# A change to a kernel

A Trainium2 kernel in Tile. Each change is traced through the code before it is run; then its result is given, and at the end why.

## The inputs

From the reference program:

~~~python
D_MODEL = 1024
BATCH = 1
SEQ = 128
DEPTH = 2
DEC_BATCH = 1
DEC_SEQ = 512
PAST_LEN = 128
GRID_W = 64
N_HEADS = 8
KV_HEADS = 2
HEAD_DIM = 64
Q_GROUP = N_HEADS // KV_HEADS
ATTN_WIDTH = N_HEADS * HEAD_DIM
KV_WIDTH = KV_HEADS * HEAD_DIM
WINDOW = 128
BLOCK = 128
AXIS_ROT = HEAD_DIM // 2
ROPE_BASE = 10000.0
LRU_WIDTH = 512
LRU_BLOCKS = 8
LRU_BW = LRU_WIDTH // LRU_BLOCKS
LRU_C = 8.0
CONV_W = 4
CONV_LEFT = 2
FOURIER_WIDTH = 512
FOURIER_GROUPS = 4
FOURIER_GW = FOURIER_WIDTH // FOURIER_GROUPS
D_FF = 2816
N_BRANCH = 3
N_SUB = 3
EPS = 1e-6
NEG = -1e30
IN_WIDTH = ATTN_WIDTH + 2 * KV_WIDTH + 2 * LRU_WIDTH + FOURIER_WIDTH
SPLITS = [ATTN_WIDTH,
          ATTN_WIDTH + KV_WIDTH,
          ATTN_WIDTH + 2 * KV_WIDTH,
          ATTN_WIDTH + 2 * KV_WIDTH + LRU_WIDTH,
          ATTN_WIDTH + 2 * KV_WIDTH + 2 * LRU_WIDTH]
kernel_name = "hybrid_diffusion_prefix_step"
f32 = jnp.float32
~~~

The reference program's inputs, by name, type and shape:

~~~text
x_prompt: float32 [1, 128, 1024]
x_sample: float32 [1, 512, 1024]
c: float32 [1, 1024]
cache_k: float32 [1, 2, 128, 2, 64]
cache_v: float32 [1, 2, 128, 2, 64]
state_lru: float32 [1, 2, 2, 512]
c_ctx: float32 [1024]
w_ada: float32 [2, 1024, 9216]
b_ada: float32 [2, 9216]
norm_w: float32 [2, 3, 1024]
final_norm_w: float32 [1024]
ffn1_wg: float32 [2, 1024, 2816]
ffn1_wu: float32 [2, 1024, 2816]
ffn1_wd: float32 [2, 2816, 1024]
ffn2_wg: float32 [2, 1024, 2816]
ffn2_wu: float32 [2, 1024, 2816]
ffn2_wd: float32 [2, 2816, 1024]
w_in: float32 [2, 1024, 2304]
w_branch_gate: float32 [2, 1024, 3072]
b_branch_gate: float32 [2, 3072]
attn_sink: float32 [2, 8]
w_attn_out: float32 [2, 512, 1024]
conv_w: float32 [2, 4, 512]
conv_b: float32 [2, 512]
lru_wa: float32 [2, 2, 8, 64, 64]
lru_ba: float32 [2, 2, 512]
lru_wi: float32 [2, 2, 8, 64, 64]
lru_bi: float32 [2, 2, 512]
lru_lambda: float32 [2, 2, 512]
w_lru_out: float32 [2, 512, 1024]
w_fourier_out: float32 [2, 512, 1024]
w_o: float32 [2, 1024, 1024]
~~~

## The kernel

This version passes the check below. Parts that the changes do not touch are left out, as marked.

~~~python
from collections import deque
from itertools import chain
import numpy as np
import concourse.bacc as bacc
import concourse.bass as bass
import concourse.tile as tile
from concourse import mybir
from concourse.bass_utils import run_bass_kernel_spmd
F32 = mybir.dt.float32
F32R = mybir.dt.float32r
BF = mybir.dt.bfloat16
AF = mybir.ActivationFunctionType
OP = mybir.AluOpType
AX = mybir.AxisListType
D, DEPTH, SEQ, LS, T, HT = 1024, 2, 128, 512, 640, 320
NK = 8
THIRDS = [(0, 6), (6, 8), (14, 8)]
EPS = 1e-6
XW, CW = 648, 644
PIECES = {0: [(0, 128, 0), (128, 320, 1)], 1: [(320, 640, 1)]}
SEGS = ((0, 0, 128), (131, 128, 512))
_SM = {}
def _sm_layout():
    n = 0
    for name, w in (("bada", DEPTH * 72), ("nw", DEPTH * 24), ("fnw", 8), ("gb", DEPTH * 24), ("cw", DEPTH * 16),
                    ("cb", DEPTH * 4), ("ba", DEPTH * 8), ("bi", DEPTH * 8), ("lam", DEPTH * 8), ("st", DEPTH * 8),
                    ("cT", 16), ("sink", DEPTH * 8)):
        _SM[name] = n
        n += w
    return n
NSM = _sm_layout()
ON_PE = ("PP", "PP", "PV", "PV", "PV", "PV", "PV", "PV")
CVD = 2
WARM = (20, 13, 1, 1, 8)
ON_POOL = (0, 4)
LAST_AT = 1
PUMPS = (0, 3)
AHEAD = 4
FILL = 32
NGATE = 2
LAG = (0, 0, 2, 4)
PAIRS = [k for j in range(4) for k in (j, j + 4)]
NTMP = 4
LRU_AT = {"a": {0: 0, 4: 1}, "f": {2: 2, 5: 3}, "r": {}}
WA = [f"WA{i}" for i in range(8)]
MM = 0.147
PROD = 12 * MM
COST = {512: 0.65, 640: 0.78, 1024: 1.22, "sums": 1.3}
def classical(l, s):
    return 6 if (l, s) == (0, 0) else 4
# ... lines 51 to 90 left out
PLAN = _plan()
second = lambda key: key[:3] + (key[3] + 1,)
LOADS = [x for kind, key, w in PLAN for x in ([(key, w)] if kind == "c" else [(key, w), (second(key), w)])]
STORED = [k for k, _ in LOADS if k[1] != "ft"]
WROW = {k: i for i, k in enumerate(STORED)}
NPE_ADA = 16
class Core:
    def __init__(self, tc, pools, io):
        self.tc, self.nc, self.io = tc, tc.nc, io
        self.sb, self.ps, self.dr = pools
# ... lines 101 to 113 left out
        self.paced, self.gen, self.t4, self.bg2 = False, None, None, deque()
        self.t4_ok = False
        self.bg, self.credit = deque(), 0.0
    def t(self, tag, shape, dt=F32, name="t"):
        self.uid += 1
        return self.sb.tile(shape, dt, name=f"{name}_{self.uid}", tag=tag)
    def tmp2(self, dt=F32):
        self.ntmp += 1
        self.odd = None
        return self.t(f"tmp{self.ntmp % NTMP}", [128, 2 * HT], dt, "tmp")
    def tmp(self, w=HT):
        if self.odd is not None:
            t, self.odd = self.odd, None
            return t[:, HT:HT + w]
        t = self.tmp2()
        self.odd = t
        return t[:, :w]
    def pair(self, d):
        t = self.t(f"X{d // 2}", [128, 2, T], F32, "x")
        return [t[:, 0, :], t[:, 1, :]]
    def pump(self, n=99, loads=99):
        nc = self.nc
        while self.n_dma < len(LOADS) and loads:
            if len(self.raw_free) <= (max(0, self.ada_max - len(self.ada_ready)) if self.ada else 0):
                break
            loads -= 1
            key, w = LOADS[self.n_dma]
            tag = self.raw_free.pop(0)
            r = self.t(tag, [128, 1032], F32, "raw")
            self.raw[key] = (r, tag)
            src = self.io["ft"] if key[1] == "ft" else self.io["w"][WROW[key], :, :w]
            nc.sync.dma_start(r[:, :w], src)
            self.n_dma += 1
        self.steps(n)
    def steps(self, n):
        while n > 0 and self.n_split < len(PLAN):
            kind, key, w = PLAN[self.n_split]
            if not (self.one(key, w) if kind == "c" else self.operand(key)):
                return
            self.n_done += 1
            n -= 1
    def arena_for(self, key, name):
        a = self.place(key)
        if a is None:
            return None
        self.free_arenas.remove(a)
        self.arena[name] = a
        return self.t(a, [128, 2, 1032], F32R, "w")
    def one(self, key, w):
        nc = self.nc
        if key not in self.raw:
            return False
        t = self.arena_for(key, key)
# ... lines 167 to 177 left out
        def low():
            nc.vector.tensor_tensor(t[:, 1, :w], r[:, :w], t[:, 0, :w].bitcast(F32), op=OP.subtract)
            self.w[key] = t
            self.raw_free.append(tag)
            self.pump(0)
# ... lines 183 to 189 left out
    def add_low(self, t, src, w):
        self.nc.scalar.activation(t[:, 1, :w], src[:, :w], AF.Copy, scale=-1.0)
        self.nc.gpsimd.dma_start(t[:, 1, :w].bitcast(F32), src[:, :w], accum_op=OP.add)
    def operand(self, key):
        nc = self.nc
        k2 = second(key)
        if self.later is not None or key not in self.raw or self.step and k2 not in self.raw:
            return False
        r0, tag0 = self.raw[key]
        r1, tag1 = self.raw[k2] if self.step else (None, None)
        L, R = slice(0, 512), slice(512, 1024)
        tt = nc.vector.tensor_tensor
        def split(name, src, w=1024, tag=()):
            if name == "e":
                a = next((a for a in ("WE0", "WE1") if a not in self.arena.values()), None)
                if a is None:
                    return False
# ... lines 207 to 217 left out
            def low():
                tt(t[:, 1, :w], src, t[:, 0, :w].bitcast(F32), op=OP.subtract)
                self.w[key, name] = t
                self.raw_free.extend(tag)
            self.bg.append((COST[w], low))
            return True
        if self.step == 0:
            if not split("a", r0[:, :1024]):
                return False
        elif self.step == 1:
            if not split("e", r1[:, R], 512):
                return False
        elif self.step == 2:
            if (key, "e") not in self.w:
                return False
            tt(r1[:, R], r1[:, L], r1[:, R], op=OP.add)
            tt(r1[:, L], r0[:, L], r1[:, L], op=OP.subtract)
        elif self.step == 3:
            if (key, "a") not in self.w:
                return False
            tt(r0[:, L], r1[:, R], r0[:, L], op=OP.subtract)
            tt(r0[:, R], r0[:, R], r0[:, L], op=OP.subtract)
        elif self.step == 4:
            if not split("c", r1[:, :1024]):
                return False
        else:
            if not split("b", r0[:, :1024], tag=(tag0, tag1)):
                return False
            del self.raw[key], self.raw[k2]
# ... lines 247 to 251 left out
    def place(self, key):
# ... lines 253 to 264 left out
        if s == "q":
            free.sort(key=lambda a: a not in WA[4:7])
        elif s == 2:
            free.sort(key=lambda a: a in WA[:4])
        return free[0] if free else None
    def get(self, key):
        while key not in self.w:
            if self.bg and (key in self.arena or self.operand_blocked()):
                self.work()
                continue
            if self.later and key in self.arena:
                self.later.popleft()()
                continue
            n = self.n_done
            self.pump(1)
            assert self.n_done > n, (key, self.free_arenas, self.arena)
        return self.w[key]
    def work(self):
        c, f = self.bg.popleft()
        self.credit -= c
        f()
    def slot(self, cost, time=PROD, ada=0, early=0):
        self.paced = True
        self.nslot += 1
        self.credit = min(self.credit + time - cost, time)
        for _ in range(len(self.bg)):
            if self.credit < self.bg[0][0] / 2:
                break
            self.work()
        def mod(n):
            if n:
                self.ada_load()
            while n > 0 and self.credit > 0 and not self.bg and self.ada_ready and self.ada_slot[0] + 1 < self.nslot:
                self.ada_step(1)
                self.credit -= 2 * COST[1024]
                n -= 1
        mod(early)
        if self.t4 and self.credit > -PROD and next(self.t4, None):
            self.credit -= 1.35
        more = True
        while more:
            more = False
            while time > 2 * PROD and self.bg and self.credit > 0:
                self.work()
            if self.gen and self.credit > 0:
                more = next(self.gen)
                if not more:
                    if self.t4_ok:
                        self.t4 = self.gen
                    self.gen = None
                self.credit -= 1.35
            if len(self.bg) < 3:
                n = self.n_done
                s = self.n_split < len(PLAN) and PLAN[self.n_split][0] == "s" and self.step in (2, 3)
                if s and self.credit < COST["sums"] / 2:
                    continue
                self.pump(1)
                if self.n_done > n:
                    more = True
                    if s:
                        self.credit -= COST["sums"]
        while self.t4 and self.credit > 0.4:
            if next(self.t4, None) is None:
                self.t4 = None
            self.credit -= 1.35
        while self.bg2 and self.credit > self.bg2[0][0] / 2:
            self.work2()
        mod(ada)
        self.paced = False
    def work2(self):
        c, f = self.bg2.popleft()
        self.credit -= c
        f()
    def last_steps(self, sums):
        self.t4_ok = True
        if not self.gen:
            self.t4 = sums
    def flush(self):
        if self.gen:
            while next(self.gen):
                pass
            self.t4, self.gen = self.gen, None
    def operand_blocked(self):
        if self.n_split == len(PLAN) or PLAN[self.n_split][0] == "c":
            return False
        key = PLAN[self.n_split][1]
        return self.step in (2, 3) and (key, "  ea"[self.step]) not in self.w
    def clear(self):
        while self.bg:
            self.work()
        while self.bg2:
            self.work2()
    def done(self, key):
        del self.w[key]
        a = self.arena.pop(key)
        if not a.startswith("WE"):
            self.free_arenas.append(a)
    def mm3(self, out, wt, c0, x, first, last):
        mm = self.nc.tensor.matmul
        wh, wl = wt[:, 0, c0:c0 + 128], wt[:, 1, c0:c0 + 128]
        mm(out, wh, x[0], start=first, stop=False)
        mm(out, wh, x[1], start=False, stop=False)
        mm(out, wl, x[0], start=False, stop=last)
    def banks(self, n):
        out = [self.ring[(self.nring + i) % len(self.ring)] for i in range(n)]
        self.nring = (self.nring + n) % len(self.ring)
        return out
    def use_banks(self, ring):
        if sorted(ring) != sorted(self.ring):
            self.ring, self.nring = list(ring), 0
    def gemm(self, key, n, rhs, half, c0=0, bank=None, stop=True, more=None):
        wt = self.get(key)
        o = more
        if more is None:
            o = self.bank[self.banks(1)[0] if bank is None else bank][:, :HT]
        for k in range(n) if more is None else (n - 2, n - 1):
            hi, lo = rhs(k)
            s = slice(half * HT, half * HT + HT)
            self.mm3(o, wt, c0 + k * 128, (hi[:, s], lo[:, s]), k == 0, stop and k == n - 1)
        return o
# ... lines 385 to 409 left out
    def hr(self, k):
        return self.hh[k], self.hl[k]
    def gemm_h(self, key, half, bank=None):
        return self.gemm(key, NK, self.hr, half, bank=bank)
    def mod(self, l, i, ty, cond, d):
        return self.mods[:, l, ty, cond, i * 8 + d:i * 8 + d + 1]
    def small(self, name, c, n=1):
        b = _SM[name] + c
        return self.sm[:, b:b + n]
    def queue_ada(self, l, i, types):
        for ty in types:
            for d in range(8):
                self.ada.append((l, i, ty, d))
    def ada_load(self):
        while self.ada and self.raw_free and len(self.ada_ready) < self.ada_max:
            l, i, ty, d = self.ada.pop(0)
            tag = self.raw_free.pop(0)
            r = self.t(tag, [128, 1032], F32, "ra")[:, :D]
            self.nc.sync.dma_start(r, self.io["ada"][l * 72 + (i * 3 + ty) * 8 + d])
            self.ada_ready.append((l, i, ty, d, r, tag))
            self.ada_slot.append(self.nslot)
    def ada_step(self, n):
        for _ in range(n):
            self.ada_load()
            if not self.ada_ready:
                return
            l, i, ty, d, r, tag = self.ada_ready.pop(0)
# ... lines 437 to 446 left out
    def ada_try(self):
        self.nslot += 1
        if self.ada_ready and self.ada_slot[0] + 2 < self.nslot:
            self.ada_step(1)
        else:
            self.ada_load()
    def ada_until(self, l, i, ty):
        while any(a[:3] == (l, i, ty) for a in self.ada) or any(a[:3] == (l, i, ty) for a in self.ada_ready):
            self.ada_max = max(1, self.ada_max)
            self.ada_step(1)
    def fin_ada(self, l, i, ty, d0, n):
        nc = self.nc
        j = (i * 3 + ty) * 8 + d0
        for c in range(2):
            m = self.mods[:, l, ty, c, i * 8 + d0:i * 8 + d0 + n]
            b = self.small("bada", l * 72 + j, n)
            nc.vector.tensor_tensor(m, m, b, op=OP.add)
            if ty == 1:
                nc.vector.scalar_tensor_tensor(m, m, 1.0, self.small("nw", l * 24 + i * 8 + d0, n),
                                               op0=OP.add, op1=OP.mult)
            elif ty == 2:
                nc.vector.tensor_scalar(m, m, 0.5, None, op0=OP.mult)
    def stats(self, d, half, late=False):
        nc = self.nc
        s = slice(half * HT, half * HT + HT)
        if d == 0:
            nc.scalar.activation(self.acc[half], self.x[d][:, s], AF.Square)
            return None
        q = self.tmp()
        nc.scalar.activation(q, self.x[d][:, s], AF.Square)
        add = lambda: nc.vector.tensor_tensor(self.acc[half], self.acc[half], q, op=OP.add)
        if late:
            return add
        add()
    def accsplit(self, half):
        nc = self.nc
        t = self.tmp2(F32R)
        self.ahi, self.alo = t[:, :HT], t[:, HT:]
        nc.scalar.activation(self.ahi, self.acc[half], AF.Copy)
        nc.vector.tensor_tensor(self.alo, self.acc[half], self.ahi.bitcast(F32), op=OP.subtract)
    def ones_mm(self):
        mm = self.nc.tensor.matmul
        o = self.bank[self.banks(1)[0]][:, :HT]
        mm(o, self.ones, self.ahi, start=True, stop=False)
        mm(o, self.ones, self.alo, start=False, stop=True)
        return o
    def post(self, *sums):
        nc = self.nc
        ms, r0, r1, r2 = ([self.tmp() for _ in sums] for _ in range(4))
        each = [(j, half, o) for j, (half, o) in enumerate(sums)]
        for j, half, o in each:
            nc.vector.tensor_scalar(ms[j], o, 1.0 / D, EPS, op0=OP.mult, op1=OP.add)
        for j, half, o in each:
            nc.scalar.activation(r0[j], o, AF.Abs_reciprocal_sqrt, scale=1.0 / D, bias=self.eps)
        for j, half, o in each:
            nc.vector.tensor_tensor(r1[j], r0[j], r0[j], op=OP.mult)
# ... lines 503 to 506 left out
    def hmake(self, l, i, half, ks, pumps=(), low1=None, at={}):
# ... lines 508 to 513 left out
        def pre(j):
            k, half = todo[j]
            hx[j] = self.tmp()
            nc.gpsimd.tensor_tensor(hx[j], self.x[k][:, sl(half)], self.rstd[half], op=OP.mult)
        def high(j):
            k, half = todo[j]
            h = hx[j]
            for a, b, c in PIECES[half]:
                p = h[:, a - half * HT:b - half * HT]
                if c == 0:
                    nc.scalar.activation(p, p, AF.Identity, bias=self.mod(l, i, 0, c, k), scale=self.mod(l, i, 1, c, k))
                else:
                    nc.vector.tensor_scalar(p, p, self.mod(l, i, 1, c, k), self.mod(l, i, 0, c, k),
                                            op0=OP.mult, op1=OP.add)
            nc.scalar.activation(self.hh[k][:, sl(half)], h, AF.Copy)
        def low(j):
            k, half = todo[j]
            e = low1 if low1 and half else nc.vector
            e.tensor_tensor(self.hl[k][:, sl(half)], hx[j], self.hh[k][:, sl(half)].bitcast(F32), op=OP.subtract)
# ... lines 533 to 550 left out
    def yout(self, half, ks):
        nc = self.nc
        for k in ks:
            y = self.tmp()
            s = slice(half * HT, half * HT + HT)
            nc.vector.scalar_tensor_tensor(y, self.x[k][:, s], self.small("fnw", k), self.rstd[half],
                                           op0=OP.mult, op1=OP.mult)
            nc.sync.dma_start(self.io["y"][k, :, s], y)
    def xadd(self, l, i, d, half, o):
        nc = self.nc
        for a, b, c in PIECES[half]:
            nc.vector.scalar_tensor_tensor(self.x[d][:, a:b], o[:, a - half * HT:b - half * HT],
                                           self.mod(l, i, 2, c, d), self.x[d][:, a:b], op0=OP.mult, op1=OP.add)
    def tail(self, l, i, key, n, rhs, ahead):
        nc = self.nc
# ... lines 566 to 574 left out
        def prod(d, half):
            o = self.gemm(key(d), n, rhs, half, more=lead.get((d, half)))
            if half == 1:
                self.done(key(d))
            return o
        def evac(d, half, o):
            self.xadd(l, i, d, half, o)
            self.stats(d, half)
        def unit(d, half):
            evac(d, half, prod(d, half))
        def h(half, ks):
            if fin:
                self.yout(half, ks)
            else:
                self.hmake(nxt[0], nxt[1], half, ks, PUMPS)
# ... lines 590 to 596 left out
        for d in range(8 - ahead):
            unit(d, 1)
            if d == 0:
                self.ada_try()
                for ty in (0, 1):
                    if not fin:
                        self.ada_until(*nxt, ty)
                self.ada_max = 0
# ... lines 605 to 616 left out
        at = {}
        def begin(j, d, o):
            self.xadd(l, i, d, 1, o)
            at.setdefault(j + 1, []).insert(0, self.stats(d, 1, True))
# ... lines 621 to 628 left out
    def finish(self, l, i, last):
# ... lines 630 to 634 left out
        def square(d):
            qs.append(self.tmp())
            nc.scalar.activation(qs[-1], x[d], AF.Square)
        def scale(d):
            nc.scalar.activation(x[d], x[d], AF.Copy, scale=self.small("fnw", d))
        add = lambda: nc.vector.tensor_tensor(self.acc[1], self.acc[1], qs.pop(0), op=OP.add)
        for d in range(8 - len(last)):
            scale(d)
        for n, (d, o) in enumerate(last):
            if d == 7:
                add()
            self.xadd(l, i, d, 1, o)
            if d == 7:
                self.accsplit(1)
            square(d)
            if 0 < n and d < 7:
                add()
        o = self.bank[self.banks(1)[0]][:, :HT]
        mm(o, self.ones, self.ahi, start=True, stop=False)
        mm(o, self.ones, self.alo, start=False, stop=False)
        mm(o, self.ones.bitcast(F32), qs[0], start=False, stop=True)
        self.post((1, o))
        for d in range(8 - len(last), 8):
            scale(d)
        for d in range(8):
            y = self.tmp()
            e = nc.gpsimd if d in ON_POOL else nc.vector
            e.tensor_tensor(y, x[d], self.rstd[1], op=OP.mult)
            (nc.scalar if d in ON_POOL else nc.sync).dma_start(self.io["y"][d, :, s], y)
    def group(self, keys, half, order=range(NK), lag=(0, 0), mid=None):
        wts = {}
        os = [self.bank[b][:, :HT] for b in self.banks(len(keys))]
        s = slice(half * HT, half * HT + HT)
        for step in range(NK + max(lag)):
            if step == NK - 2 and mid:
                mid()
            for n, (key, o) in enumerate(zip(keys, os)):
                i = step - lag[n]
                if 0 <= i < NK:
                    if i == 0:
                        wts[n] = self.get(key)
                    k = order[i]
                    self.mm3(o, wts[n], k * 128, (self.hh[k][:, s], self.hl[k][:, s]), i == 0, i == NK - 1)
        if half == 1:
            for k in keys:
                self.done(k)
        return os
    def second_half(self, l, i):
        nc = self.nc
        for ty in (0, 1):
            self.ada_until(l, i, ty)
        self.whole()
        s = slice(HT, 2 * HT)
        order = PAIRS
        def mul(k):
            nc.vector.tensor_tensor(self.xf[k], self.x[k][:, s], self.rstd[1], op=OP.mult)
            nc.scalar.activation(self.xf[k], self.xf[k], AF.Identity, bias=self.mod(l, i, 0, 1, k),
                                 scale=self.mod(l, i, 1, 1, k))
            nc.scalar.activation(self.hh[k][:, s], self.xf[k], AF.Copy)
        def low(k):
            nc.vector.tensor_tensor(self.hl[k][:, s], self.xf[k], self.hh[k][:, s].bitcast(F32), op=OP.subtract)
        for n in range(8 + 2):
            if n < 8:
                mul(order[n])
            if n >= 2:
                low(order[n - 2])
    def whole(self):
        t = [self.t(f"RA{6 + n}", [128, 2 * XW], F32, "xf") for n in range(2)]
        self.xf = [t[k // 4][:, k % 4 * HT:k % 4 * HT + HT] for k in range(8)]
    def sums(self, again):
        nc = self.nc
        tt = nc.vector.tensor_tensor
        f = lambda x: x.bitcast(F32)
        h0, h1 = slice(0, HT), slice(HT, 2 * HT)
        if again:
            self.whole()
            for k in (0, 4, 1, 5, 2, 6, 3, 7):
                tt(self.xf[k], f(self.hh[k][:, h1]), f(self.hl[k][:, h1]), op=OP.add)
                if k >= 4:
                    yield True
        self.T = {}
        def split(dst, src):
            nc.scalar.activation(dst[0], src, AF.Copy)
            return lambda: tt(dst[1], src, f(dst[0]), op=OP.subtract)
        lows = []
        for j, a in enumerate(WA[4:]):
            while a not in self.free_arenas:
                yield True
            self.free_arenas.remove(a)
            x = self.t(a, [128, 3, 2, HT], F32R, "T")
            for n in range(3):
                self.T[n + 1, j] = x[:, n, 0, :], x[:, n, 1, :]
            x12, x22 = self.xf[j], self.xf[j + 4]
            t1 = self.tmp()
            tt(t1, x12, f(self.hh[j][:, h0]), op=OP.subtract)
            tt(t1, t1, f(self.hl[j][:, h0]), op=OP.subtract)
            new = [split(self.T[1, j], t1)]
            yield True
            tt(x12, x22, x12, op=OP.subtract)
            new.append(split(self.T[3, j], x12))
            tt(x22, x22, t1, op=OP.subtract)
            new.append(split(self.T[2, j], x22))
            yield True
            for z in lows:
                z()
            lows = new
            yield True
        for z in lows:
            z()
        yield True
        yield False
        lows = []
        for j in range(4):
            x22 = self.xf[j + 4]
            tt(x22, f(self.hh[j + 4][:, h0]), x22, op=OP.subtract)
            tt(x22, x22, f(self.hl[j + 4][:, h0]), op=OP.add)
            dst = self.hh[j][:, h1], self.hl[j][:, h1]
            new = split(dst, self.xf[j + 4])
            for z in lows:
                z()
            lows = [new]
            yield True
        lows[0]()
    def ffn(self, l, i, first=None):
        nc = self.nc
        hid = {}
        sums = None
        self.t4_ok = False
        def hidden(f):
            r = f - f0
            if r not in hid:
                hid[r] = self.t(f"RA{r}", [128, 2, XW], F32R, "hid")
            return hid[r]
        def evac(f, half, og, ou, pump=1):
            h = hidden(f)
            s = slice(half * HT, half * HT + HT)
            sg, hd = self.tmp(), self.tmp()
            nc.scalar.activation(sg, og, AF.Silu)
            nc.vector.tensor_tensor(hd, ou, sg, op=OP.mult)
            nc.scalar.activation(h[:, 0, s], hd, AF.Copy)
            low = lambda: nc.vector.tensor_tensor(h[:, 1, s], hd, h[:, 0, s].bitcast(F32), op=OP.subtract)
            if pump is None:
                self.bg.appendleft((0.47, low))
                return
            self.pump(pump)
            low()
        def unit(f, ada=0, early=0):
            og = [self.gemm_h((l, i, "g", f), half) for half in (1, 0)]
            self.done((l, i, "g", f))
            self.slot(0.0, 6 * NK * MM, ada, early)
            for half in (1, 0):
                ou = self.gemm_h((l, i, "u", f), half)
                if half == 0:
                    self.done((l, i, "u", f))
                elif f == classical(l, i) - 1:
                    self.last_steps(sums)
                evac(f, half, og[1 - half], ou, None)
                self.slot(0.5, 3 * NK * MM, ada * half, early * half)
        def pair(f):
# ... lines 794 to 797 left out
            def finish(n):
                tt(up[n], up[n], gate[n], op=OP.mult)
                h = hidden(f + n)
                nc.scalar.activation(h[:, 0, :T], up[n], AF.Copy)
                self.bg2.append((COST[T], lambda: tt(h[:, 1, :T], up[n], h[:, 0, :T].bitcast(F32), op=OP.subtract)))
            def posts(x, isup):
                U, V = x[0][:, hi], x[1][:, hi]
                def p0(o):
                    nc.scalar.activation(U, o[0], AF.Copy)
                    side(0.0)
                def p1(o):
                    tt(U, U, o[1], op=OP.add)
                    side(0.47)
                def p2(o):
                    tt(V, U, o[2], op=OP.add)
                    side(0.47)
                def p3(o):
                    tt(V, V, o[3], op=OP.add)
                    side(0.47, ada=1)
                def p4(o):
                    nc.scalar.activation(x[0][:, lo], o[0], AF.Copy if isup else AF.Silu)
                    side(0.0)
                def p5(o):
                    tt(x[1][:, lo], U, o[2], op=OP.add)
                    if isup:
                        finish(1)
                    else:
                        nc.scalar.activation(x[1], x[1], AF.Silu)
                    side(0.47 + COST[T] * isup)
                def p6(o):
                    tt(U, U, o[3], op=OP.add)
                    if isup:
                        finish(0)
                    else:
                        nc.scalar.activation(U, U, AF.Silu)
                    side(0.47 + COST[T] * isup)
                return p0, p1, p2, p3, p4, p5, p6
            for n, (a, x) in enumerate((("g", gate), ("u", up))):
                while n and self.bg2:
                    self.work2()
                x += self.tmp2(), self.tmp2()
                self.strassen((l, i, a, f), 4 * n, posts(x, n))
        self.use_banks(range(8))
        for f0, nf in THIRDS:
            hid.clear()
            n = classical(l, i) if f0 == 0 else 0
            if f0 == 0:
                keys = [(l, i, a, f) for f in (0, 1) for a in "gu"]
                if first:
                    os = first(keys)
                    for f in (0, 1):
                        for half in range(2):
                            if (f, half) == (1, 1):
                                os.append(self.gemm_h(keys[3], 1))
                            evac(f, half, os[2 * f + 4 * half], os[2 * f + 4 * half + 1])
                    for k in keys:
                        self.done(k)
                    self.pump(2)
                    sums = self.sums(True)
                    for f in range(2, n):
                        if f == 3:
                            self.gen = sums
                        unit(f, 1, 1)
                else:
                    def mid():
                        self.post((1, self.ones_mm()))
                        self.pump(2)
                        self.second_half(l, i)
                    os = self.group(keys, 0, lag=LAG, mid=mid)
                    evac(0, 0, os[0], os[1], pump=0)
                    evac(1, 0, os[2], os[3], pump=0)
                    os = self.group(keys, 1, PAIRS, LAG)
                    self.pump(1)
                    sums = self.gen = self.sums(False)
                    evac(0, 1, os[0], os[1], None)
                    evac(1, 1, os[2], os[3], None)
                    self.slot(1.0, 12 * NK * MM)
                    for f in range(2, n):
                        unit(f)
                if n < nf:
                    self.flush()
            for f in range(f0 + n, f0 + nf, 2):
                pair(f)
            self.clear()
            if f0 == THIRDS[-1][0]:
                self.free_arenas += WA[4:]
            self.use_banks(range(8))
            rhs = lambda k: (hid[k][:, 0, :T], hid[k][:, 1, :T])
            key = lambda d: (l, i, "d", f0, d)
            if f0 == THIRDS[-1][0]:
                self.tail(l, i, key, nf, rhs, AHEAD)
                return
            self.ada_until(l, i, 2)
            self.ada_max = 2
            if f0 and first:
                self.bg2.extend((0.2, lambda f=f: f()) for f in self.softplus())
            lead = [self.gemm(key(d), nf - 2, rhs, half, stop=False) for d in range(2) for half in range(2)]
            for d in range(8):
                for half in range(2):
                    o = self.gemm(key(d), nf, rhs, half, more=lead.pop(0) if lead else None)
                    if half == 1:
                        self.done(key(d))
                    self.xadd(l, i, d, half, o)
                    if d == (4 if first else 2):
                        self.ada_max = 0
                    self.slot(0.65 if half == 0 else 0.5, 3 * nf * MM, int(d < (6 if first else 3)))
            self.ada_max = 1
            if n == nf:
                self.flush()
    def mixer(self, l):
        nc, tc = self.nc, self.tc
        bank = self.bank
        mm = nc.tensor.matmul
        self.ada_max = 2
        half_s = lambda h: slice(h * HT, h * HT + HT)
        qraw = [self.t(f"RA{4 + t // 2}", [128, 2, XW], F32, "qraw") for t in (0, 2)]
        kvr = self.t("RA6", [128, 2 * XW], F32, "kvraw")
        rtmp = self.t("RA7", [128, 2, XW], F32, "rtmp")
        qr = [qraw[t // 2][:, t % 2, :T] for t in range(4)]
        if "WA7" in self.free_arenas:
            self.free_arenas.remove("WA7")
        assert "WA7" not in self.arena.values()
        kraw = self.t("WA7", [128, 2064], F32, "kraw")
        vraw = kvr[:, :T]
        cos, sin = kvr[:, T:T + LS], rtmp[:, 1, :LS]
        keys = [(l, "q", t) for t in ("k", 0, "v", 1)]
        def kevac(half, o):
            if half == 0:
                nc.scalar.activation(kraw[:, 0:320], o, AF.Copy)
            else:
                nc.scalar.activation(kraw[:, 320:384], o[:, :64], AF.Copy)
                nc.scalar.activation(kraw[:, 512:768], o[:, 64:320], AF.Copy)
        q = [None] * 4
        def take():
            a = next(a for a in WA[4:7] if a in self.free_arenas)
            self.free_arenas.remove(a)
            return a
# ... lines 935 to 939 left out
        def rope1(t):
            if t == "k":
                nc.vector.stream_shuffle(kraw[:, 896:896 + 640], kraw[:, 128:768], swap)
                nc.vector.tensor_tensor(sk, sk, seg(sin), op=OP.mult)
                nc.gpsimd.tensor_tensor(rk, rk, seg(cos), op=OP.mult)
                return
            r, s = qr[t][:, 128:640], sh[t % 2]
            nc.vector.stream_shuffle(s, r, swap)
            nc.vector.tensor_tensor(s, s, sin, op=OP.mult)
            nc.gpsimd.tensor_tensor(r, r, cos, op=OP.mult)
        def rope2(t):
            if t == "k":
                nc.vector.tensor_tensor(rk, rk, sk, op=OP.add)
                nc.scalar.activation(kt[:, 0, :768], kraw[:, :768], AF.Copy)
                return
            r = qr[t][:, 128:640]
            q[t] = self.t(f"RA{t}", [128, 2, XW], F32R, "q")
            nc.vector.tensor_tensor(r, r, sh[t % 2], op=OP.add)
            nc.scalar.activation(q[t][:, 0, :T], qr[t], AF.Copy)
        def rope3(t):
            if t == "k":
                nc.vector.tensor_tensor(kt[:, 1, :768], kraw[:, :768], kt[:, 0, :768].bitcast(F32), op=OP.subtract)
            else:
                nc.vector.tensor_tensor(q[t][:, 1, :T], qr[t], q[t][:, 0, :T].bitcast(F32), op=OP.subtract)
        for half in range(2):
# ... lines 965 to 974 left out
            if half == 0:
# ... lines 976 to 979 left out
                spill = [self.dr.tile([128, T], F32, name=f"spill{l}_{d}") for d in range(8)]
# ... lines 981 to 1004 left out
        V = self.t(take(), [128, 2064], F32, "vx")[:, :768].rearrange("p (a b) -> p a b", a=6)
# ... lines 1006 to 1029 left out
        def yr_evac(j, half, o):
# ... lines 1031 to 1035 left out
            def square():
                nonlocal a
                a = self.tmp()
                nc.scalar.activation(a, y, AF.Square, scale=0.044715 ** 0.5)
            def cubic():
                nc.vector.scalar_tensor_tensor(a, a, 1.0, y, op0=OP.add, op1=OP.mult)
            later.append(square)
            later.append(cubic)
            later.append(lambda: nc.scalar.activation(a, a, AF.Tanh, scale=0.7978845608028654))
            later.append(lambda: nc.vector.scalar_tensor_tensor(y, a, 1.0, y, op0=OP.add, op1=OP.mult))
        def filler():
# ... lines 1047 to 1065 left out
        def gate(b, d, half):
# ... lines 1067 to 1075 left out
            tg = gates[d, half] = self.tmp()
            nc.scalar.activation(tg, o, AF.Tanh, scale=0.5, bias=self.hgb[:, c:c + 1])
            if half == 1:
                self.done(key)
# ... lines 1080 to 1082 left out
        def fill(n):
            for _ in range(n):
                if next(fil, self) is self:
                    return
        self.use_banks((0, 1, 2, 3))
# ... lines 1088 to 1096 left out
        slots = [w7[:, i, :1024] for i in range(2)] + [self.t(x, [128, 2 * T], F32, "pt")[:, :1024] for x in ("X0", "X1")]
        slots = [x.rearrange("p (c q) -> p c q", c=4) for x in slots]
        self.use_banks((0, 1))
        LOW, UPP = self.masks[:, 0:128], self.masks[:, 128:256]
# ... lines 1101 to 1109 left out
        def s1(pair):
            n = units[pair[0]][0]
            qc, kc, kv, masks = blocks[n]
            N = 128 * len(kv)
# ... lines 1114 to 1120 left out
            for i, j in ((0, 0), (0, 1), (1, 0)):
                for u, h, o, qs, ks in each:
                    mm(o, qs[i], ks[j], start=i + j == 0, stop=i == 1 and not masks)
            for i, (c, m) in enumerate(masks):
                for u, h, o, qs, ks in each:
# ... lines 1126 to 1132 left out
            for u, h, o, qs, ks in each:
                nc.scalar.activation(pt_[:, u % 4, :N], o, AF.Exp, bias=sm[:, n % 2, 1, h:h + 1], scale=0.125,
                                     accum_out=sm[:, n % 2, 2, h:h + 1])
            e = sm[:, n % 2, 3, two]
            nc.vector.tensor_tensor(e, sm[:, n % 2, 1, two], self.small("sink", l * 8, 8)[:, two], op=OP.add)
            nc.scalar.activation(e, e, AF.Exp)
        def sums(pair):
            n, h = units[pair[0]]
            e, z = (sm[:, n % 2, i, h:h + 5:4] for i in (3, 2))
            nc.vector.tensor_tensor(e, e, z, op=OP.add)
            nc.vector.reciprocal(e, e)
        def norm(pair):
            for u in pair:
                n, h = units[u]
                w = pt_[:, u % 4, :128 * len(blocks[n][2])]
                nc.scalar.activation(w, w, AF.Copy, scale=sm[:, n % 2, 3, h:h + 1])
        def slot(u):
            return slots[(u // 4 * 2 + u % 2) % 4], slice(u // 2 % 2 * 128, u // 2 % 2 * 128 + 128)
        def s2(u):
            kv = blocks[units[u][0]][2]
            N = 128 * len(kv)
            o = bank[4 + u % 2]
            for c in range(len(kv)):
                nc.tensor.transpose(o[:, c * 128:c * 128 + 128], pt_[:, u % 4, c * 128:c * 128 + 128], self.ident)
            pt, cols = slot(u)
            o = o[:, :N].rearrange("p (c q) -> p c q", q=128)
            nc.scalar.activation(pt[:, :len(kv), cols], o, AF.Copy)
        def s3(u):
            n, h = units[u]
            kv = blocks[n][2]
            for c, v in enumerate(kv):
                for g in range(2):
                    mm(bank[6 + n % 2][64 * g:64 * g + 64, h * 128:h * 128 + 256], V[:, v, 64 * g:64 * g + 64],
                       slot(u + g)[0][:, c, :], start=c == 0, stop=c == len(kv) - 1)
        def s4(n):
            qc = blocks[n][0]
            o = bank[6 + n % 2]
            for t in range(4):
                nc.scalar.activation(q[t][:, 0, qc:qc + 128], o[:, t * 128:t * 128 + 128], AF.Copy)
            for t in range(4):
                nc.vector.tensor_tensor(q[t][:, 1, qc:qc + 128], o[:, t * 128:t * 128 + 128],
                                        q[t][:, 0, qc:qc + 128].bitcast(F32), op=OP.subtract)
        NU = len(units)
        for u in range(0, NU + 8, 2):
# ... lines 1177 to 1192 left out
            if u < NU:
                sums((u, u + 1))
            if u % 4 == 2:
                self.ada_try()
# ... lines 1197 to 1207 left out
        def lru(j):
            L = [self.t(f"WA{4 + a}", [128, 3, CW], F32, "lru") for a in range(2)]
            L = [x[:, b, :] for x in L for b in range(3)]
            XH = self.t("WA6", [128, 2, CW], F32R, "xh")
# ... lines 1212 to 1219 left out
            for dr in range(2):
                bias = l * 8 + dr * 4 + j
                for gate in range(2):
                    for half in range(2):
# ... lines 1224 to 1226 left out
                        nc.scalar.activation(L[gate][:, s], o, AF.Sigmoid,
                                             bias=self.small("bi" if gate else "ba", bias))
                    yield
                if dr == 1:
                    self.done(key)
                r, ig, a, u, t = L[:5]
                nc.scalar.activation(a, r, AF.Exp, scale=self.csp[:, 0, bias:bias + 1])
                nc.scalar.activation(u, r, AF.Exp, scale=self.csp[:, 1, bias:bias + 1])
                nc.scalar.activation(t, r, AF.Tanh, scale=self.csp[:, 2, bias:bias + 1])
                yield
                nc.vector.scalar_tensor_tensor(u, u, 1.0, t, op0=OP.add, op1=OP.mult)
# ... lines 1238 to 1242 left out
                for n, (pc, t0, ln) in enumerate(SEGS):
                    A, B, H = a[:, pc:pc + ln], u[:, pc:pc + ln], hd[:, pc:pc + ln]
                    if dr:
                        A, B, H = A[:, ::-1], B[:, ::-1], H[:, ::-1]
                    nc.vector.tensor_tensor_scan(H, A, B, self.small("st", bias) if n else 0.0, OP.mult, OP.add)
                e = 127 if dr == 0 else 0
                nc.vector.tensor_copy(self.sto[:, bias:bias + 1], hd[:, e:e + 1])
                hv.append(hd)
                yield
# ... lines 1252 to 1263 left out
        def merge_out(d):
            if d not in merged:
                if d < 4:
                    m = self.t(f"RA{d}", [128, 2, XW], F32R, "mg")
                    merged[d] = m[:, 0, :T], m[:, 1, :T]
                else:
                    if not spare:
                        for a in WA[4:7]:
                            m = self.t(a, [128, 3, T], F32R, "mg")
                            spare.extend(m[:, i, :] for i in range(3))
                    merged[d] = spare.pop(0), spare.pop(0)
            return merged[d]
        def step():
            while side:
                if next(side[0], self) is self:
                    side.pop(0)
                    continue
                return
        def drain():
            while side:
                step()
        def gate_pair(b, d, after=None):
            for half in range(2):
                if (d, half) in gates:
                    continue
                for _ in gate(b, d, half):
                    pass
                if after:
                    next(after, None)
                step()
        def merge(b, rhs, after=None):
# ... lines 1295 to 1349 left out
        CC, SC, CP, SP_, ALT = fc[:, 0:128], fc[:, 128:256], fc[:, 256:384], fc[:, 384:512], fc[:, 512:770]
# ... lines 1351 to 1355 left out
        def fold(g, half, o):
            X = xfr[g % 2]
            nc.scalar.activation(X[:, half_s(half)], o, AF.Copy)
            if half == 1:
                E, O = eo[g % 2][:, :256], eo[g % 2][:, 256:]
                nc.vector.tensor_copy(E[:, 0:1], X[:, 128:129])
                nc.vector.tensor_copy(O[:, 0:1], X[:, 128:129])
                rev = X[:, 385:640][:, ::-1]
                nc.vector.tensor_tensor(E[:, 1:256], X[:, 129:384], rev, op=OP.add)
                nc.vector.tensor_tensor(O[:, 1:256], X[:, 129:384], rev, op=OP.subtract)
        def four1(g):
            X = xfr[g % 2]
            E, O = eo[g % 2][:, :256], eo[g % 2][:, 256:]
# ... lines 1369 to 1380 left out
        def four2(g):
            ft = self.get((l, "ft", 0))
            Th, Tl = f5[:, g % 2, 0, :], f5[:, g % 2, 1, :]
            P, Q, R = bank[6][:, 0:258], bank[7][:, 0:258], bank[6][:, 384:512]
# ... lines 1385 to 1401 left out
            nc.vector.tensor_tensor(four[g][:, 1, :T], y, four[g][:, 0, :T].bitcast(F32), op=OP.subtract)
        def xf(g):
            for half in range(2):
                o = self.gemm_h((l, "xf", g), half)
                fold(g, half, o)
                if half == 1:
                    self.done((l, "xf", g))
                    self.nslot += 1
                    self.ada_try()
                self.pump(1)
        xf(0)
        xf(1)
        four1(0)
        xf(2)
        four2(0)
        four1(1)
        xf(3)
        four2(1)
        four1(2)
        def rest():
            four2(2)
            four1(3)
            yield
            four2(3)
            self.done((l, "ft", 0))
            self.free_arenas.append("WA7")
            yield
# ... lines 1429 to 1432 left out
    def start(self):
        nc, io = self.nc, self.io
        S = self.sb
        self.sm = S.tile([128, NSM], F32, name="small")
        nc.sync.dma_start(self.sm, io["small"])
        self.hh = [S.tile([128, T], F32R, name=f"hh{k}") for k in range(8)]
        self.hl = [S.tile([128, T], F32R, name=f"hl{k}") for k in range(8)]
        self.bank = [self.ps.tile([128, 512], F32, name=f"bank{i}") for i in range(8)]
        acc = S.tile([128, T], F32, name="acc")
        self.acc = [acc[:, :HT], acc[:, HT:]]
        self.rstd = [S.tile([128, HT], F32, name=f"rstd{i}") for i in range(2)]
        self.mods = S.tile([128, DEPTH, 3, 2, 24], F32, name="mods")
        self.sto = S.tile([128, DEPTH * 8], F32, name="sto")
        self.att = S.tile([128, 2, 4, 8], F32, name="att")
        self.ident = S.tile([128, 128], F32, name="ident")
        self.identb = S.tile([128, 128], BF, name="identb")
        self.masks = S.tile([128, 256], BF, name="masks")
        self.ones = S.tile([128, 128], F32R, name="ones")
        self.nsink = S.tile([128, DEPTH * 8], F32, name="nsink")
        self.hgb = S.tile([128, DEPTH * 24], F32, name="hgb")
        self.csp = S.tile([128, 3, DEPTH * 8], F32, name="csp")
        self.one1 = S.tile([128, 1], F32, name="one1")
        self.warm = S.tile([128, 1], F32, name="warm")
        nc.vector.memset(self.one1, 1.0)
        self.eps = S.tile([128, 1], F32, name='eps')
        nc.vector.memset(self.eps, EPS)
        self.wk = S.tile([128, 6, DEPTH * 8], F32, name="wk")
        sc = S.tile([128, 8, 2], F32, name="sc")
        self.junk = acc.bitcast(BF)[:, :D]
        j32 = S.tile([128, 128], F32, name="one")
# ... lines 1463 to 1467 left out
        def load(d, types=(0, 1)):
            for ty in types:
                r = self.t(f"RA{(2 * d + ty) % 8}", [128, 2 * XW], F32, "an")
                nc.sync.dma_start(r[:, :D], io["adan"][2 * d + ty] if on_pe(ty, d) else io["ada"][ty * 8 + d])
                chunks[d, ty] = r
# ... lines 1473 to 1488 left out
        def warm(n, alone=True):
            for _ in range(n):
                mm(bank[6][:, :256], self.masks[:, :128], self.masks, start=alone, stop=alone)
# ... lines 1492 to 1497 left out
        self.rows = S.tile([128, 2, D], F32, name="rows")
# ... lines 1499 to 1503 left out
        def ada_pe(d, types=(0, 1), w=0):
            for ty in types:
                if on_pe(ty, d):
                    o = bank[3 if d == 1 else 7][:, 4 * d + 2 * ty:4 * d + 2 * ty + 2]
                    for k in range(8):
                        mm(o, chunks[d, ty][:, k * 128:k * 128 + 128], sc[:, k, :], start=k == 0, stop=k == 7)
                        warm(w)
                        yield
# ... lines 1512 to 1605 left out
            def __init__(self, e):
                self.e = e
            def __getattr__(self, name):
                return lambda *a, **k: todo.append(lambda: getattr(self.e, name)(*a, **k))
# ... lines 1610 to 1614 left out
        act.activation(e, u, AF.Tanh, scale=1.0 / 32)
# ... lines 1616 to 1619 left out
        for _ in range(4):
# ... lines 1621 to 1635 left out
    def run(self):
        first = self.start()
        for l in range(DEPTH):
            self.ffn(l, 0, first)
            first = None
            self.mixer(l)
            self.ffn(l, 2)
        assert not self.ada and not self.ada_ready
        self.nc.sync.dma_start(self.io["st"], self.sto)
def tables():
# ... lines 1646 to 1652 left out
    C = cos[ax, :, j]
    S = sin[ax, :, j] * np.where(hi, 1.0, -1.0)[:, None].astype(np.float32)
# ... lines 1655 to 1664 left out
def prepare(inputs):
# ... lines 1666 to 1671 left out
    def tile_(w, m):
        c = w[:, m * 128:m * 128 + 128]
        return c.reshape(-1, 128, 128).transpose(1, 0, 2).reshape(128, -1)
    W = np.zeros((len(STORED), 128, 1024), np.float32)
# ... lines 1676 to 1724 left out
    def put(name, v):
        sm[:, _SM[name]:_SM[name] + v.shape[1]] = v
# ... lines 1727 to 1743 left out
OUTS = {"y": (8, 128, T), "nk": (DEPTH, 128, 128), "nv": (DEPTH, 128, 128), "st": (128, DEPTH * 8)}
def build(tc, **io):
    with tc.tile_pool(name="sb", bufs=1) as sb, \
            tc.tile_pool(name="ps", bufs=1, space=bass.MemoryType.PSUM) as ps, \
            tc.tile_pool(name="dr", bufs=1, space=bass.MemoryType.DRAM) as dr, tc.manual_schedule():
        Core(tc, (sb, ps, dr), io).run()
def finish(r):
    y = r["y"].reshape(D, T).T
    nk = r["nk"].reshape(DEPTH, 2, 64, SEQ).transpose(0, 3, 1, 2)[None]
    nv = r["nv"].reshape(DEPTH, 2, 64, SEQ).transpose(0, 3, 1, 2)[None]
    st = r["st"].reshape(128, DEPTH, 2, 4).transpose(1, 2, 3, 0).reshape(1, DEPTH, 2, 512)
    f = np.ascontiguousarray
    return f(y[None, :SEQ]), f(y[None, SEQ:]), f(nk), f(nv), f(st)
def kernel(**inputs):
    nc = bacc.Bacc("TRN2", target_bir_lowering=False, num_devices=1, dynamic_dma_scratch_size=1024)
    arrays = prepare(inputs)
    io = {n: nc.dram_tensor(n, a.shape, F32, kind="ExternalInput").ap() for n, a in arrays.items()}
    for n, s in OUTS.items():
        io[n] = nc.dram_tensor(n, s, F32, kind="ExternalOutput").ap()
    with tile.TileContext(nc) as tc:
        build(tc, **io)
    r = run_bass_kernel_spmd(nc, [arrays], core_ids=[0]).results[0]
    return finish(r)
~~~

## The check

Each version is built for the chip and then run in the instruction-level simulator with its race detector on. The run must end, and the outputs must be finite and agree with the reference within bounds. A version can fail by a data race, a semaphore race, a deadlock, NaN or inf, wrong values, a read of memory that it has not written, or a refusal by the build. The simulator fills memory that was never written with NaN and refuses most reads of bytes that still belong to an earlier tile. Tile gives a tile its slot at its first write; tiles of one tag take their slots in the order in which the code first writes them, while other ready work may be reordered; a deadlock over slots is found when the kernel is built. The race detector takes semaphore waits and drains, with what follows from them, as order. Queue order serves between TensorE's matmuls and transposes, except in the row-tile case below; on another engine it does not order a compute instruction's write after an earlier compute instruction's read, whatever the distance. It also counts as data races, when nothing orders them, two engines on one PSUM bank and 32-partition quadrant, reads included; two matmuls from different row tiles of one tiling mode into one bank and quadrant; and two Pool instructions in which different Q7 cores both read or both write the same 16 partitions, the cores being counted from each operand's start partition. A wait on an engine's compute instruction covers its earlier compute instructions. Most reads of SBUF or PSUM bytes last written under another tensor's name are refused, padding included.

## Change 1, to the kernel above

~~~diff
--- before.py
+++ after.py
@@ -688,8 +688,12 @@
         order = PAIRS
         def mul(k):
             nc.vector.tensor_tensor(self.xf[k], self.x[k][:, s], self.rstd[1], op=OP.mult)
-            nc.scalar.activation(self.xf[k], self.xf[k], AF.Identity, bias=self.mod(l, i, 0, 1, k),
-                                 scale=self.mod(l, i, 1, 1, k))
+            if k < 4:
+                nc.scalar.activation(self.xf[k], self.xf[k], AF.Identity, bias=self.mod(l, i, 0, 1, k),
+                                     scale=self.mod(l, i, 1, 1, k))
+            else:
+                nc.vector.tensor_scalar(self.xf[k], self.xf[k], self.mod(l, i, 1, 1, k), self.mod(l, i, 0, 1, k),
+                                        op0=OP.mult, op1=OP.add)
             nc.scalar.activation(self.hh[k][:, s], self.xf[k], AF.Copy)
         def low(k):
             nc.vector.tensor_tensor(self.hl[k][:, s], self.xf[k], self.hh[k][:, s].bitcast(F32), op=OP.subtract)
@@ -738,6 +742,10 @@
             for z in lows:
                 z()
             lows = new
+            if j == 1 and not again:
+                for z in lows:
+                    z()
+                lows = []
             yield True
         for z in lows:
             z()
@@ -866,9 +874,11 @@
                     os = self.group(keys, 0, lag=LAG, mid=mid)
                     evac(0, 0, os[0], os[1], pump=0)
                     evac(1, 0, os[2], os[3], pump=0)
+                    sums = self.gen = self.sums(False)
+                    for _ in range(6):
+                        next(sums)
                     os = self.group(keys, 1, PAIRS, LAG)
                     self.pump(1)
-                    sums = self.gen = self.sums(False)
                     evac(0, 1, os[0], os[1], None)
                     evac(1, 1, os[2], os[3], None)
                     self.slot(1.0, 12 * NK * MM)
~~~

### Trace

**Step 1, the diff.**
- Hunk 1, `mul` in `second_half`: for k of 4 to 7 the affine on `self.xf[k]` ([128,320], tag RA7) moves from ScalarE to VectorE, with two [128,1] scalars from `mods`.
- Hunk 2, `sums`: at `j == 1 and not again` the fresh `lows` run at once and the list is emptied. This touches `self.T` (WA5), `xf` and the tmp tile `t1`.
- Hunk 3, `ffn`: `sums(False)` is created before `group(keys, 1, ...)` and stepped six times. This touches WA4/WA5, `free_arenas`, `self.gen`, `self.T` and the tmp rotation.

**Step 2, hunk 1: operands and values.**
The old form is `Identity(scale*x + bias)` with bias `mod(l, i, 0, 1, k)` and scale `mod(l, i, 1, 1, k)`. The new one is `tensor_scalar(x, x, mod 1, mod 0, op0=mult, op1=add)`, that is x*scale+bias, so the order is right. Cond 1 suits half 1, since `PIECES[1]` is `[(320, 640, 1)]`. Both scalars are F32 slices of `mods`; the Trainium skill (DVE scalar operands) requires two pointer scalars to share a dtype, and they do. Input, output and scalars all start at partition 0 in SBUF. Input and output are the same access pattern, so there is no partial overlap. Rounding may differ by an fp32 ulp, and `low` computes its remainder from the same `xf`, so the high/low split stays consistent.

**Step 3, hunk 1: ordering.**
For k = 4 VectorE writes `xf[4]` (the multiply), rewrites it in place, then ScalarE copies it to `hh[4]`. Can the second VectorE instruction see stale data? Every one of these accesses goes through a Tile-tracked tile, and no critical section surrounds them; Tile emits the waits for RAW, WAR and WAW. `manual_schedule` sits around the build, yet the kernel carries no waits of its own anywhere printed, so the semaphores remain Tile's. That the scalars are made is ensured by `ada_until(l, i, ty)` for ty 0 and 1 at the head of `second_half`.

**Step 4, hunk 3: what six steps execute.**
With WA4 and WA5 free:
- next 1: `self.T = {}`, removes WA4, allocates T, forms t1 from `xf[0]`, `hh[0]` and `hl[0]` in h0, writes T[1,0] high, yields.
- next 2: `xf[4] - xf[0]` into `xf[0]`, T[3,0] high, `xf[4] -= t1`, T[2,0] high, yields.
- next 3: `lows` is empty, becomes three closures, j = 0 is not 1, yields.
- next 4 and 5: the same for j = 1 with WA5, `xf[1]`, `xf[5]`.
- next 6: the three closures of j = 0 run, `lows = new`, then the added branch runs the three of j = 1 and empties the list; yields.
No `yield False` is reached: j = 2 and j = 3 still lie ahead, so its value is not swallowed. The generator cannot be exhausted, so no StopIteration arises. When resumed at j = 2, `z in lows` finds nothing to run twice, and j = 3's closures run after the loop as before.

**Step 5, does this spoil what group 1 reads?**
`group(keys, 1, ...)` reads `self.hh[k][:, s], self.hl[k][:, s]` with s = 320:640. The first phase of `sums` reads only `h0` of hh and hl and writes `xf`, `t1` and T. The writes into `h1`, `dst = self.hh[j][:, h1], self.hl[j][:, h1]`, come after `yield False`. Those remain behind group 1.

**Step 6, is `xf` complete?**
`mid` runs inside group 0 at step 6 and calls `second_half`; its loop of ten trips emits `mul` for all eight and `low` for all eight (n = 2 to 9). So every reader of the unmodified `xf`, the `low` calls included, is emitted before `sums` alters it. The `hh`/`hl` h0 halves were already operands of group 0. `sums(False)` skips `self.whole()`, so it uses the names from `mid`. Hidden tiles of the first third have r = 0 to 5, leaving RA6 and RA7 alone.

**Step 7, tmp rotation.**
Four tags with two halves give eight live pieces. The half-0 evacs use `pump=0` with `low()` immediate, so they leave nothing pending. The two t1 pieces are allocated, and all their readers are emitted by next 6. Then evac(0,1) and evac(1,1) take four pieces with two pending lows in `bg`. This is lighter than leaving a t1 reader pending across them.
What if WA5 is not free? Then nexts 4 to 6 only yield and j = 0's closures stay pending across group 1. Two evacs take four pieces and the next t1 a fifth; with the first t1 that is six of eight halves. The following `slot(1.0, 12 * NK * MM)` has about 13 us of credit at 1.35 per step, enough to run j = 1 if group 1's `done` freed WA5. If it stays occupied longer, the same wait existed before the move.

**Step 8, arenas.**
Are WA4/WA5 still owned when taken? The loop `while a not in self.free_arenas` guards that; `done` returns an arena only after deleting `self.w[key]`, which exists only after the low part was emitted. Tile's release covers the remaining PE reads. The release of WA4 to WA6 at the mixer's end is in left-out lines, but the mixer is fully emitted before this ffn.
Can early removal starve `get`? Within group 1 all four keys are already in `self.w`, so `get` needs no arena. Its end frees four arenas before `self.pump(1)`. `sums` eventually took all of WA[4:] anyway, and weights are consumed in plan order. `place` is partly left out; its exact choice for the next keys is not seen, so a changed placement remains the residual doubt.

**Step 9, other state.**
`self.gen` is set before group 1, but only `slot` and `flush` consume it; neither group nor `pump` does. `self.T = {}` comes earlier, with no strassen product of the previous ffn outstanding. `last_steps(sums)` still receives the same generator. No PSUM bank is touched by `sums`, and the ring order of group 0, `ones_mm` and group 1 is unchanged. Each added VectorE or ScalarE read of `hh` shares it only with PE reads.

**Step 10, weighing.**
No certain fault appears. The riskiest new access is the in-place change of `xf` and the early claim of WA4/WA5 before group 1. It is closed by `self.mm3(..., (self.hh[k][:, s], self.hl[k][:, s]), ...)`, which does not read `xf`, and by the `free_arenas` test. Hidden placement could still upset the build, with low likelihood. The forecast is a pass.

Verdict before the run: it passes the check (chance of passing: 86 in 100).

### Result

The version passed the check. It also gave the right result on a Trainium2 chip.

## Why change 1 passed

A near version deadlocked:

~~~text
DeadlockException: Deadlock detected!
Tile raw_676_10407 (needed by I-10408, InstDMACopy from kernel.py::145) is waiting for a slot of tag 'raw2' of pool 'sb' (bufs=1); all of that tag's slots are held by raw_648_9985.
Tile tmp_671_10335 (needed by I-10336, InstActivation from kernel.py::776) is waiting for a slot of tag 'tmp2' of pool 'sb' (bufs=1); all of that tag's slots are held by tmp_658_10082.
If the tiles on a line above must be live at the same time, raise bufs= for their tag or give some of them another tag.
  line 1769, in kernel: with tile.TileContext(nc) as tc:
~~~

From that version to this one:

~~~diff
--- before.py
+++ after.py
@@ -743,4 +743,8 @@
                 z()
             lows = new
+            if j == 1 and not again:
+                for z in lows:
+                    z()
+                lows = []
             yield True
         for z in lows:
~~~

The weak place is the tmp rotation. `sums` takes `t1 = self.tmp()`, and the last reader of `t1` is the deferred closure from `split(self.T[1, j], t1)`. Without the added lines, j = 1's closures run only on the third step of j = 2, behind `while a not in self.free_arenas` for WA6. Meanwhile each `evac` takes `sg, hd = self.tmp(), self.tmp()`, and `f"tmp{self.ntmp % NTMP}"` returns to the same tag at the fourth new tile.

The near version's message shows this: `tmp_671` of tag tmp2 waits on `tmp_658`. Its activation at kernel.py::776 is, counting lines, `nc.scalar.activation(sg, og, AF.Silu)`. `tmp_658` is likely the tile with j = 1's `t1`, since emitting those closures early is the only difference. The last read of `t1` then comes after the Silu in program order, and under `tc.manual_schedule()` it stays queued on VectorE behind the multiply that needs the Silu's `sg`, so the slot cannot be freed. The raw2 line likely follows from a VectorE read queued behind it.

The branch `if j == 1 and not again:` runs `z()` for all three closures and sets `lows = []`. The last read of that `t1` is therefore emitted before any later tile wants its tag, and no closure runs twice. The rule comes from the message and the code: bufs=1, tags reused in written order.

The trace in hindsight. The forecast was right. Step 4 decided it, by running the added branch; step 7 found the right resource and called the result "lighter than leaving a t1 reader pending across them", but did not see that the lines are essential.

Step 7 is false where it measures safety as "six of eight halves". Tags rotate, so free halves elsewhere do not help: one held tile blocks the fourth new tile after it, whatever the total. Its "the same wait existed before the move" omits that, before the move, no `t1` was live across the two half-1 evacs.

Step 10 names the wrong weak place: it calls the in-place change of `xf` and the early claim of WA4/WA5 the riskiest, while the near version failed on a tmp tag.

Step 8 rested partly on left-out `place`; the result settles that doubt, and the doubt about WA5 did not bite. The counts of six steps and about 13 us recount correctly.

To carry over. When a generator with deferred closures is stepped earlier than other users of a rotating bufs=1 tag, find the last reader of each temporary it holds, and check that it is emitted before the rotation returns to that tag; counting free halves is not enough.
